# A change to a kernel

A Trainium2 kernel in raw Bass. Each change is traced through the code before it is run; then its result is given, and at the end why.

## The inputs

From the reference program:

~~~python
D_MODEL = 1024
BATCH = 1
SEQ = 1024
DEPTH = 2
N_MIXERS = 2
N_LRU_LAYERS = (DEPTH + N_MIXERS - 1) // N_MIXERS
N_RWKV_LAYERS = DEPTH // N_MIXERS
D_RNN = 1280
LRU_BLOCKS = 10
LRU_BLOCK = D_RNN // LRU_BLOCKS
CONV_WIDTH = 4
LRU_C = 8.0
LRU_MIN_RAD = 0.9
LRU_MAX_RAD = 0.999
RW_HEAD = 64
RW_HEADS = D_MODEL // RW_HEAD
LORA_DECAY = 64
LORA_AAA = 64
LORA_MV = 32
LORA_GATE = 160
N_SHIFT_MIX = 6
RW_GN_EPS = 64e-5
D_FF = ((8 * D_MODEL // 3 + 255) // 256) * 256
D_PLE = 256
RMS_EPS = 1e-6
_first_inputs = first_inputs
_narrow_inputs = first_inputs
DEPTH_2 = 1
CONV_WIDTH_2 = D_MODEL
CONV_SIZE = 31
SSM_WIDTH = D_MODEL // 2
SSM_GROUP = 16
SSM_GROUPS = SSM_WIDTH // SSM_GROUP
SSM_STATE = 64
DT_MIN = 0.001
DT_MAX = 0.1
LN_EPS = 1e-5
IN_SPLITS = (2 * CONV_WIDTH_2, CONV_WIDTH_2, SSM_WIDTH, SSM_WIDTH, D_MODEL, D_MODEL)
IN_WIDTH = sum(IN_SPLITS)
IN_OFFSETS = [int(v) for v in np.cumsum(IN_SPLITS)[:-1]]
_drawn_inputs = setup_inputs
def setup_inputs(seed=0):
    out = dict(first_inputs(seed))
    for name, value in second_inputs(seed + 1).items():
        if name != "x":
            out[name + "_2"] = value
    return out
def setup_inputs(seed=0):
    import zlib
    import numpy as np
    out = dict(_drawn_inputs(seed))
    spreads = {}
    factors = {'conv_b_2': 5.302,
     'conv_ln_gain_2': 3.648,
     'conv_ln_bias_2': 8.0,
     'ssm_lambda_re_2': 64.0,
     'ssm_lambda_im_2': 40.872,
     'ssm_log_dt_2': 44.208,
     'ssm_b_re_2': 57.296,
     'ssm_b_im_2': 58.672,
     'ssm_c_re_2': 58.928,
     'ssm_c_im_2': 56.64,
     'b_ssm_glu_2': 61.1,
     'post_norm_gain_2': 3.592}
    for name, (base, spread) in spreads.items():
        noise = np.random.default_rng([zlib.crc32(name.encode()), seed]).standard_normal(out[name].shape)
        drawn = base * np.exp(spread * noise) if base else spread * noise
        out[name] = jnp.asarray(drawn.astype(out[name].dtype))
    for name, factor in factors.items():
        out[name] = (out[name] * factor).astype(out[name].dtype)
    return out
~~~

## The kernel

This version passes the check below. Parts that the changes do not touch are left out, as marked.

~~~python
import numpy as np
import concourse.bass as bass
from concourse import mybir
from contextlib import ExitStack
P = 128
T = 1024
HALF = 512
D = 1024
DT = D // P
RNN = 1280
RT = RNN // P
FF = 2816
# ... lines 13 to 42 left out
CONSTS = ["ident", "mean", "heads"]
# ... lines 44 to 58 left out
def build(nc, A, out, stop=None, start=None):
# ... lines 60 to 63 left out
    with ctx:
# ... lines 65 to 125 left out
        def after(name, n):
            s = sig(name)
            return s.sem, s.at(n)
# ... lines 129 to 144 left out
        class Flow:
            def __init__(self):
                self.strips, self.turn_of = [], []
                self.loads, self.nth_load, self.raw, self.came, self.guard = [], {}, [], [], {}
# ... lines 149 to 151 left out
            def strip(self, w, kt, bank=None):
# ... lines 153 to 156 left out
                self.raw.append(wraw[j % 2][:, 0:kt * P].rearrange("p (k n) -> p k n", n=P))
# ... lines 158 to 160 left out
            def unit(self, raw, half, came):
                self.strips.append((None, half))
                self.raw.append(raw)
# ... lines 164 to 192 left out
            def hi(self, act, upto):
                while self.next_hi <= min(upto, len(self.strips) - 1):
# ... lines 195 to 200 left out
                    act.activation(self.slot(whi, n), self.raw[n], ACT.Copy).then_inc(*tick("w_hi"))
# ... lines 202 to 206 left out
            def one_lo(self, eng, n):
                eng.wait_ge(*after("w_hi", n + 1))
                eng.tensor_tensor(self.slot(wlo, n), self.raw[n], self.slot(whi, n).bitcast(fp32), ALU.subtract)\
# ... lines 210 to 311 left out
        class Fast:
            SLOT = (2, 3, 0, 1, 3, 4, 5)
            TURN = (0, 1, 2, 0, 2, 0, 0)
            def __init__(self, W, raw, e, s, hx, lx):
                self.W, self.raw, self.e, self.s, self.hx, self.lx = W, raw, e, s, hx, lx
                self.units, self.turns, self.half_of, self.source, self.before = [], [], [], [], None
            def quad(self, first, second, half, order=range(7)):
                W, q = self.W, len(self.units)
                if q == 0:
                    self.before = W.loads[-1]
# ... lines 322 to 328 left out
            def block(self, k, half):
                return self.raw[:, k, :, 0:half * P]
# ... lines 331 to 338 left out
            def sum1(self, dve, q):
# ... lines 340 to 342 left out
                dve.wait_ge(*after("w_lo", (self.units[q - 1][2] if q > 0 else self.before) + 1))
# ... lines 344 to 547 left out
        class FastFeed:
            FIRST = (0, 2, 1, 3, 4, 5, 6)
            def __init__(self, W, l, fast, X, Z, lr, room):
                self.W, self.l, self.fast, self.X, self.Z, self.lr = W, l, fast, X, Z, lr
                self.p, self.ph, self.pl_, self.gate, self.up, self.g = room
                w_in, w_out = A[f"ffn_in{l}"], A[f"ffn_out{l}"]
# ... lines 554 to 566 left out
                for at, half in FAST_GROUPS:
                    for h in range(2):
                        cols = slice(at * P, (at + 2 * half) * P)
                        fast.quad(w_out[4 * h:4 * h + 2, :, cols], w_out[4 * h + 2:4 * h + 4, :, cols], half)
# ... lines 571 to 584 left out
            def emit(self, block, tail, ahead=3):
                W, X, Z, fast, lr = self.W, self.X, self.Z, self.fast, self.lr
                at_gate, at_proj, inner, count = self.at_gate, self.at_proj, self.inner, self.count
                cap = at_proj[-1] + ahead
# ... lines 589 to 909 left out
        PAIRS = T // (2 * CHUNK)
# ... lines 911 to 923 left out
        class SsmPrepare:
# ... lines 925 to 1010 left out
            def on_vector(self, dve):
# ... lines 1012 to 1081 left out
                def turned(a, b):
                    if a == 0:
                        ch(dve.tensor_copy(rp[:, 0, 0, :], V["cs"]))
                        ch(dve.tensor_copy(rp[:, 0, 1, :], V["sn"]))
                    for i in range(a, b):
                        cmul(rp[:, i + 1, 0, :], rp[:, i + 1, 1, :], rp[:, i, 0, :], rp[:, i, 1, :], rp[:, i, 0, :], rp[:, i, 1, :],
                             V["t"], V["t2"])
# ... lines 1089 to 1143 left out
                turned(0, 9)
# ... lines 1145 to 1190 left out
        class TimeMixIn:
# ... lines 1192 to 1254 left out
            def emit(self, block, last_read):
# ... lines 1256 to 1261 left out
                heads = const[:, 2, :]
# ... lines 1263 to 1351 left out
                def _(pe):
# ... lines 1353 to 1359 left out
                    def sums(turn, src, name):
                        W.enter(pe, turn)
                        for h in range(2):
                            mm = pe.matmul(W.half(turn, h), heads, src[:, h * HALF:(h + 1) * HALF], start=True, stop=True)
# ... lines 1364 to 1568 left out
                def _(dve):
# ... lines 1570 to 1616 left out
                    def before(m):
# ... lines 1618 to 1683 left out
                    for m in range(2):
                        run_sums(m)
                        before(m)
                    finish(0)
                    for m in range(2, DT):
# ... lines 1689 to 1692 left out
                        if m < DT - 1:
                            before(m)
                            finish(m - 1)
                        else:
                            finish(m - 1)
                            before(m)
# ... lines 1699 to 1712 left out
        def first_layer():
            PART = (5, 5)
            with ExitStack() as c:
# ... lines 1716 to 1723 left out
                raw = at("hawk_y", [P, RT - 1, T], fp32, 72)
# ... lines 1725 to 1789 left out
                raw_y = [gates[1] if n == RT - 1 else raw[:, n, :] for n in range(RT)]
# ... lines 1791 to 2074 left out
                                            "gelu", "rec_lead")})
                    retire({"par_in": 16, "gain_in": 16, "const_in": 16, "gw_in_0": 16 * RT, "gw_in_1": 16 * RT, "prep": chain_n.pop(), "prep_exp": 1,
                            "prep_log": 1, "eps": 1, "conv": 4 * RT})
                    F.emit(block, tail, 0)
                    @block.vector
                    def _(dve):
                        dve.tensor_scalar(mu1[:, :], par[:, COL["rw_mu"]:COL["rw_mu"] + 6 * DT], -1.0, 1.0, ALU.mult, ALU.add)\
                           .then_inc(*tick("mu1"))
                        dve.tensor_scalar(ka1[:, :], par[:, COL["rw_k_a"]:COL["rw_k_a"] + DT], -1.0, 1.0, ALU.mult, ALU.add)\
                           .then_inc(*tick("mu1"))
                    M.emit(block, F.at_gate[-1])
                F.passed()
                fast.passed()
                Y.passed()
                M.passed()
                prepare.passed()
                tail.passed()
                W.passed()
                operands_passed(2)
        @stage
        def rwkv_scan(QD, pc, o, room):
            NC = T // CHUNK
            PAIRS = NC // 2
            LEVELS = 5
            RING = 4
            smask, slevel, sfirst, seye, ops, rt = room.mask, room.level, room.first, room.eye, room.ops, room.rt
            G, BK, UV, XX, Gx, NT, Wt = room.G, room.BK, room.UV, room.XX, room.Gx, room.NT, room.Wt
            AV, WA, S, grown, ys = room.AV, room.WA, room.S, room.grown, room.ys
            bank = [ps[b // 2][:, b % 2, :] for b in range(8)]
            eight = [b.rearrange("p (m t) -> p m t", m=DT) for b in bank]
            four = [b.rearrange("p (m t) -> p m t", m=4) for b in bank]
            AT, RTS, BT, KT, VT = range(5)
            TURNED = ((AT, VT), (BT, KT))
            def half(e):
                return slice(e * HEAD, (e + 1) * HEAD)
            def by_m(t):
                return t.unsqueeze(1).to_broadcast([P, DT, CHUNK])
            turn, incs = {}, []
# ... lines 2113 to 2120 stand in the diff
                claim(("raw", n), 3)
            def claim_time(p, z, y):
                for e in range(2):
                    claim(("time", p, z, y, e), 2)
            def claim_state(n):
                claim(("S", n))
                claim(("yu", n))
                claim(("ys", n))
            def claim_last(n):
                claim(("WA", n))
                claim(("AV", n))
            claim_score(0)
            claim_raw(0)
            claim_score(1)
            claim_raw(1)
            claim_time(0, 0, 0)
            claim_time(0, 0, 1)
            claim_time(0, 1, 0)
            for p in range(PAIRS + 1):
                n0, n1 = 2 * p - 2, 2 * p + 2
                if p > 0:
                    claim(("U", n0), 2)
                if p < PAIRS:
                    claim_time(p, 1, 1)
                if p > 0:
                    claim_state(n0)
# ... lines 2147 to 2159 stand in the diff
            def place(key):
                return 4 + turn[key] % RING
            def used(t):
                return sum(incs[t % RING:t:RING])
            def enter(pe, key):
                t = turn[key]
                if t >= RING:
                    pe.wait_ge(*after(f"ring_{t % RING}", used(t)))
            def out(key):
                return tick(f"ring_{turn[key] % RING}")
            def gone(key):
                t = turn[key]
                return after(f"ring_{t % RING}", used(t) + incs[t])
            def part_gone(key, n):
                t = turn[key]
                return after(f"ring_{t % RING}", used(t) + n)
            def order(n, l):
                return 2 * LEVELS * (n // 2) + 2 * l + n % 2
            def shorter(n, l):
                return 2 * (LEVELS - 1) * (n // 2) + 2 * l + n % 2
            with nc.Block() as block:
                @block.sync
                def _(sp):
                    def load(p):
                        sp.wait_ge(*after("pe_time", 4 * p))
                        for h in range(2):
                            sp.dma_start(ops[:, 4 * h:4 * h + 4, :, :].rearrange("p m j t -> p (m j t)"),
                                         QD[p, :, 4 * h:4 * h + 4, :, :].rearrange("p m j t -> p (m j t)"))\
                              .then_inc(*tick(f"ops_in_{h}", 16))
                    def load_rt(p):
                        if p >= 1:
                            sp.wait_ge(*after("pe_y", 2 * p))
                        sp.dma_start(rt[:, :, :], QD[p, :, :, RTS, :]).then_inc(*tick("rt_in", 16))
                    room.store_last(sp)
                    for name in KEPT[0:10]:
                        sp.wait_ge(*after(name, 0))
                    for p in range(PAIRS):
                        if p + 1 < PAIRS:
                            load(p + 1)
# ... lines 2199 to 2207 stand in the diff
                                    pe.wait_ge(*after("op_out_rr_0", 0))
                            else:
                                pe.wait_ge(*after(f"ops_in_{h}", 16 * (n // 2)))
                            for e in range(2):
                                enter(pe, ("score", n, h, e))
                            for m in range(4 * h, 4 * h + 4):
                                for z, src in enumerate((BT, KT)):
                                    for e in range(2):
                                        r = half(e if z == 0 else 1 - e)
                                        mm = pe.matmul(four[place(("score", n, h, e))][r, m - 4 * h, :].rearrange("p (j t) -> p j t", j=2),
                                                       x[half(e), m, src, :], x[half(e), m, AT:RTS + 1, :],
                                                       start=True, stop=True)
                            mm.then_inc(*tick("pe_score"))
                    def raw(n):
                        x = ops[:, :, :, (n % 2) * CHUNK:(n % 2 + 1) * CHUNK]
                        enter(pe, ("raw", n))
                        for m in range(DT):
                            for e in range(2):
                                mm = pe.matmul(eight[place(("raw", n))][half(e), m, :], x[half(e), m, BT, :], x[half(e), m, AT, :],
                                               start=True, stop=True)
# ... lines 2228 to 2233 stand in the diff
                            for e in range(2):
                                mm = pe.transpose(eight[place(("time", p, z, y, e))][:, m, :],
                                                  ops[half(e), m, TURNED[z][y], :], seye[half(e), :])
                        mm.then_inc(*tick("pe_time"))
                    def w_ready(n, l):
                        if l == 0:
                            pe.wait_ge(*after("sc_turned", 2 * n + 2))
                        else:
                            pe.wait_ge(*after("sc_XT", 2 * shorter(n, l - 1) + 2))
                        pe.wait_ge(*after("sc_NT", order(n, l) + 1))
                    def w_tile(n, l, m):
                        a = n % 2
                        for e in range(2):
                            mm = pe.matmul(eight[2 * a][half(e), m, :], NT[half(1 - e), a, (5 * (n // 2) + l) % 3, m, :],
                                           XX[half(1 - e), n % 4, 1, m, :], start=True, stop=True)
                        return mm
                    def x_tile(n, l, m):
                        a = n % 2
                        for e in range(2):
                            mm = pe.matmul(eight[2 * a + 1][half(e), m, :], Wt[half(e), a, m, :], XX[half(e), n % 4, 0, m, :],
                                           start=True, stop=True)
                        return mm
                    def w_beside(n, l, x=None, u=None):
                        if x is not None:
                            pe.wait_ge(*after("sc_W", order(*x) + 1))
                        w_ready(n, l)
                        if u is not None:
                            u_ready(u)
                        for m in range(DT):
                            w = w_tile(n, l, m)
                            if m == DT - 1:
                                w.then_inc(*tick("pe_W"))
                            if x is not None:
                                last_x = x_tile(*x, m)
                            if u is not None:
                                last_u = u_tile(u, m)
                        if x is not None:
                            last_x.then_inc(*tick("pe_XX"))
# ... lines 2272 to 2278 left out
                    def last(n):
                        a = n % 2
                        pe.wait_ge(*after("sc_XX", order(n, LEVELS - 1) + 1))
                        pe.wait_ge(*gone(("time", n // 2, 0, 1, 1)))
                        pe.wait_ge(*gone(("score", n, 1, 1)))
                        enter(pe, ("WA", n))
                        enter(pe, ("AV", n))
                        for m in range(DT):
                            for e in range(2):
                                pe.matmul(eight[place(("WA", n))][half(e), m, :], UV[half(e), n % 4, e, m, :],
                                          XX[half(e), n % 4, 0, m, :], start=True, stop=True)
                            for e in range(2):
                                mm = pe.matmul(eight[place(("AV", n))][half(e), m, :], G[half(1 - e), n % 4, e, m, 0:CHUNK],
                                               UV[half(1 - e), n % 4, e, m, :], start=True, stop=True)
                        mm.then_inc(*tick("pe_last"))
                    def u_ready(n):
                        pe.wait_ge(*gone(("AV", n)))
                        pe.wait_ge(*after("sc_S", n + 1))
                        enter(pe, ("U", n))
                    def u_tile(n, m):
                        a = n % 2
                        for e in range(2):
                            pe.matmul(eight[place(("U", n))][half(e), m, :], XX[half(e), n % 4, 0, m, :], AV[half(e), a, m, :],
                                      start=True, stop=False)
                        for e in range(2):
                            mm = pe.matmul(eight[place(("U", n))][half(e), m, :], WA[half(e), a, m, :], S[half(e), a, m, :],
                                           start=False, stop=True)
                        return mm
                    def u_step(n):
                        u_ready(n)
                        for m in range(DT):
                            mm = u_tile(n, m)
                        mm.then_inc(*tick("pe_U"))
                    def state(n):
                        a = n % 2
                        pe.wait_ge(*gone(("U", n)))
                        pe.wait_ge(*gone(("time", n // 2, 1, 1, 1)))
                        enter(pe, ("S", n))
                        for m in range(DT):
                            for e in range(2):
# ... lines 2319 to 2329 stand in the diff
                            for e in range(2):
                                mm = pe.matmul(eight[place(("ys", n))][half(e), m, :], S[half(e), a, m, :], rt[half(e), m, a * CHUNK:(a + 1) * CHUNK],
                                               start=True, stop=True)
                        mm.then_inc(*tick("pe_y"))
                    for n in range(2):
                        score(n)
                        raw(n)
                    in_time(0, 0, 0)
                    in_time(0, 0, 1)
                    in_time(0, 1, 0)
                    for p in range(PAIRS):
                        a, b, n0, n1 = 2 * p, 2 * p + 1, 2 * p - 2, 2 * p + 2
                        before, ahead = p > 0, p < PAIRS - 1
                        w_beside(a, 0, u=n0 if before else None)
                        in_time(p, 1, 1)
# ... lines 2345 to 2381 stand in the diff
                        act.wait_ge(*after("pe_W", order(n, l) + 1))
                        act.activation(Wt[:, n % 2, :, :], eight[2 * (n % 2)], ACT.Copy).then_inc(*tick("sc_W"))
                    def bx_out(n):
                        act.wait_ge(*part_gone(("raw", n), 1))
                        if n >= 2:
                            act.wait_ge(*after("sc_NT", order(n - 2, LEVELS - 1) + 1))
# ... lines 2388 to 2399 stand in the diff
                                   .then_inc(*out(("time", p, z, y, e)))
                    def last_out(n):
                        a = n % 2
                        act.wait_ge(*after("pe_last", n + 1))
                        if n >= 2:
                            act.wait_ge(*after("pe_U", n - 1))
                        act.activation(WA[:, a, :, :], eight[place(("WA", n))], ACT.Copy).then_inc(*out(("WA", n)))
                        act.activation(AV[:, a, :, :], eight[place(("AV", n))], ACT.Copy).then_inc(*out(("AV", n)))
                    def u_out(n):
                        act.wait_ge(*after("pe_U", n + 1))
                        act.activation(UV[half(1), n % 4, 1, :, :], eight[place(("U", n))][half(1), :, :], ACT.Copy)\
                           .then_inc(*out(("U", n)))
                    def y_out(n):
                        act.wait_ge(*after("pe_y", n + 1))
                        if n >= 1:
                            act.wait_ge(*gone(("yu", n - 1)))
                        act.activation(ys[:, :, :], eight[place(("ys", n))], ACT.Copy).then_inc(*out(("ys", n)))
                    bx_out(0)
                    bx_out(1)
                    time_out(0, 0, 0)
                    time_out(0, 0, 1)
                    time_out(0, 1, 0)
                    for name in ("op_out_ks_0", "op_out_ks_1", "op_out_ab_0", "op_out_ab_1"):
                        act.wait_ge(*after(name, 0))
                    for p in range(PAIRS):
                        a, b, n0, n1 = 2 * p, 2 * p + 1, 2 * p - 2, 2 * p + 2
                        before, ahead = p > 0, p < PAIRS - 1
# ... lines 2427 to 2457 stand in the diff
                        u_out(n)
                        y_out(n)
                @block.gpsimd
                def _(pl):
                    def eye(n):
                        pl.wait_ge(*part_gone(("raw", n), 1))
                        pl.tensor_tensor(XX[:, n % 4, 0, :, :], XX[:, n % 4, 0, :, :], by_m(seye[:, :]), ALU.add)\
                          .then_inc(*tick("sc_eye_added"))
                    def level(n, l):
                        k = 5 * (n // 2) + l
                        if k >= 3:
                            pl.wait_ge(*after("pe_W", order(n, l - 3) + 1 if l >= 3 else order(n - 2, l + 2) + 1))
                        pl.tensor_tensor(NT[:, n % 2, k % 3, :, :], Gx[:, n % 2, :, :], by_m(slevel[:, l, :]), ALU.mult)\
                          .then_inc(*tick("sc_NT"))
                    def ready(n):
                        pl.wait_ge(*gone(("raw", n)))
                    pl.wait_ge(*after("sc_const", 64))
                    for p in range(PAIRS):
                        pair, n1 = (2 * p, 2 * p + 1), 2 * p + 2
                        if p == 0:
                            for n in pair:
                                eye(n)
                                ready(n)
                                level(n, 0)
                            for l in (1, 2):
                                for n in pair:
                                    level(n, l)
                        for l in (3, 4):
                            for n in pair:
                                level(n, l)
                        if p < PAIRS - 1:
                            for n in (n1, n1 + 1):
                                eye(n)
                                ready(n)
                                level(n, 0)
                            for l in (1, 2):
                                for n in (n1, n1 + 1):
# ... lines 2495 to 2505 stand in the diff
                            for e in range(2):
                                dve.tensor_tensor(G[:, n % 4, e, 4 * h:4 * h + 4, :], four[place(("score", n, h, e))],
                                                  smask[:, :, :].rearrange("p a t -> p (a t)").unsqueeze(1).to_broadcast([P, 4, P]),
                                                  ALU.mult).then_inc(*out(("score", n, h, e)))
                    def raw_out(n):
                        dve.wait_ge(*after("pe_raw", n + 1))
                        if n >= 4:
                            dve.wait_ge(*after("pe_U", n - 3))
                        dve.tensor_tensor(XX[:, n % 4, 0, :, :], eight[place(("raw", n))], by_m(sfirst[:, :]), ALU.mult)\
                           .then_inc(*out(("raw", n)))
                    def turn_over(n, name):
                        for e in range(2):
                            dve.transpose(XX[half(1 - e), n % 4, 1, :, :].rearrange("p m t -> p (m t)"),
                                          XX[half(e), n % 4, 0, :, :].rearrange("p m t -> p (m t)")).then_inc(*tick(name))
                    def turned(n):
                        dve.wait_ge(*after("sc_eye_added", n + 1))
                        turn_over(n, "sc_turned")
                    def x_out(n, l):
                        k = order(n, l)
                        dve.wait_ge(*after("pe_XX", k + 1))
                        if l > 0:
                            dve.wait_ge(*after("sc_XX", order(n, l - 1) + 1))
                        dve.tensor_tensor(XX[:, n % 4, 0, :, :], eight[2 * (n % 2) + 1], XX[:, n % 4, 0, :, :], ALU.add).then_inc(*tick("sc_XX"))
                        if l < LEVELS - 1:
                            dve.wait_ge(*after("sc_XX", k + 1))
                            turn_over(n, "sc_XT")
                    def u_out(n):
                        dve.wait_ge(*after("pe_U", n + 1))
                        dve.tensor_copy(UV[half(0), n % 4, 0, :, :], eight[place(("U", n))][half(0), :, :]).then_inc(*out(("U", n)))
                    def state_out(n):
                        a = n % 2
                        dve.wait_ge(*after("pe_S", n + 1))
                        dve.wait_ge(*after("sc_S", n + 1))
                        dve.tensor_tensor(grown[:, :, :], eight[place(("S", n))], S[:, a, :, :], ALU.add).then_inc(*out(("S", n)))
                        dve.wait_ge(*gone(("S", n)))
                        if n >= 1:
                            dve.wait_ge(*after("pe_y", n))
                        dve.tensor_tensor(S[:, 1 - a, :, :], grown[:, :, :], pc[:, :, n:n + 1].to_broadcast([P, DT, HEAD]), ALU.mult)\
                           .then_inc(*tick("sc_S"))
                    def y_out(n):
                        dve.wait_ge(*after("pe_y", n + 1))
                        dve.wait_ge(*gone(("ys", n)))
                        dve.tensor_tensor(o[:, :, n * CHUNK:(n + 1) * CHUNK], eight[place(("yu", n))], ys[:, :, :], ALU.add)\
                           .then_inc(*out(("yu", n)))
                    dve.memset(S[:, 0, :, :], 0.0).then_inc(*tick("sc_S"))
                    dve.wait_ge(*after("sc_const", 64))
                    for n in range(2):
                        score_out(n)
                        raw_out(n)
                        turned(n)
                    for p in range(PAIRS):
                        a, b, n0, n1 = 2 * p, 2 * p + 1, 2 * p - 2, 2 * p + 2
                        before, ahead = p > 0, p < PAIRS - 1
                        if before:
                            u_out(n0)
# ... lines 2561 to 2592 stand in the diff
                        y_out(n)
            passed({"sc_const": 64, "scan_in_a": 16, "scan_in_b": 144})
            passed({"ops_in_0": 16 * (PAIRS - 1), "ops_in_1": 16 * (PAIRS - 1), "rt_in": 16 * PAIRS,
                    "pe_score": 2 * NC, "pe_time": 2 * NC, "sc_eye_added": NC, "sc_turned": 2 * NC,
                    "sc_XT": 2 * (LEVELS - 1) * NC})
            passed({f"ring_{b}": sum(incs[b::RING]) for b in range(RING)})
            passed({n: LEVELS * NC for n in ("pe_W", "pe_XX", "sc_W", "sc_NT", "sc_XX")})
            passed({n: NC for n in ("pe_raw", "pe_last", "pe_U", "pe_S", "pe_y")})
            passed({"sc_S": NC + 1})
        class TimeMixOut:
            def __init__(self, W, o, hi, lo, bn, rs, sq):
                self.W, self.o, self.hi, self.lo, self.bn, self.rs, self.sq = W, o, hi, lo, bn, rs, sq
                self.xs = [(hi[:, k, :], lo[:, k, :]) for k in range(DT)]
                self.vars = [W.extra(k % 2) for k in range(4)]
                self.sums = [W.extra(2 + k % 2) for k in range(DT)]
                self.vars += [W.extra(2 + k % 2) for k in range(4, DT)]
                self.at = [W.strip(A["rw_o"][m, :, :], DT) for m in range(2)]
                self.at += [W.strip(A["rw_o"][m, :, :], DT) for m in range(2, DT)]
            def emit(self, block, Y, fast):
                W, o, at = self.W, self.o, self.at
                heads = const[:, 2, :]
                @block.sync
                def _(sp):
                    def load(k):
                        if k >= 3:
                            sp.wait_ge(*after("ro_b", k - 2))
                        sp.dma_start(self.bn[:, k % 3, :], BN[k, :, :]).then_inc(*tick(f"ro_bn_in_{k % 3}", 16))
                    def back(k):
                        sp.wait_ge(*after("ro_gated", k + 1))
                        m = GATE_AT[k]
                        sp.dma_start(H[:, m, :], HS_[m, :, :]).then_inc(*tick("h_back_a" if k < 6 else "h_back_b", 16))
                    W.load(sp, at[0])
                    load(0)
                    W.load(sp, at[1])
                    for k in range(1, DT):
                        load(k)
                        if k == 2:
                            W.load(sp, at[3])
# ... lines 2631 to 2639 left out
                def _(pe):
                    def head_sum(turn, src, name):
                        W.enter(pe, turn)
                        for h in range(2):
                            mm = pe.matmul(W.half(turn, h), heads, src[:, h * HALF:(h + 1) * HALF], start=True, stop=True)
# ... lines 2645 to 3261 left out
        def ssm(U_, y, rs):
            HS = SC * SSM_H
            with ExitStack() as c:
# ... lines 3265 to 3279 left out
                with nc.Block() as block:
# ... lines 3281 to 3296 left out
                    def _(pe):
# ... lines 3298 to 3304 left out
                        def turned(k):
                            pe.wait_ge(*after("su_c", k + 1))
                            if k >= 1:
                                pe.wait_ge(*after("su_t", k))
                            for g in range(8):
                                mm = pe.transpose(ps[1][:, g // 4, (g % 4) * P:(g % 4 + 1) * P],
                                                  uc[:, k % 2, g, :, :].rearrange("p j h -> p (j h)"), ident)
                            mm.then_inc(*tick("pe_ut"))
# ... lines 3313 to 3362 left out
                        for k in range(SU):
                            if k + 1 < SU:
                                chunks(k + 1)
                            turned(k)
# ... lines 3367 to 3382 left out
                    def _(act):
                        def turned(k):
                            act.wait_ge(*after("pe_ut", k + 1))
                            act.activation(ut[:, 8 * k:8 * k + 8, :].rearrange("p g c -> p (g c)"), flat[1], ACT.Copy).then_inc(*tick("su_t"))
# ... lines 3387 to 3396 left out
                        turned(0)
                        turned(1)
                        states(0)
                        turned(2)
                        states(1)
                        turned(3)
# ... lines 3403 to 3516 left out
def square_constants():
# ... lines 3518 to 3521 left out
    c[CIX["heads"]] = i // HEAD == j // HEAD
# ... lines 3523 to 3584 left out
~~~

## The check

Each version is built for the chip and then run in the instruction-level simulator with its race detector on. The run must end, and the outputs must be finite and agree with the reference within bounds. A version can fail by a data race, a semaphore race, a deadlock, NaN or inf, wrong values, a read of memory that it has not written, or a refusal by the build. The simulator fills memory that was never written with NaN and refuses most reads of bytes that still belong to an earlier tile.

## Change 1, to the kernel above

~~~diff
--- before.py
+++ after.py
@@ -2113,8 +2113,8 @@
             def claim(key, by=1):
                 turn[key] = len(incs)
                 incs.append(by)
-            def claim_score(n):
-                for h in range(2):
+            def claim_score(n, halves=(0, 1)):
+                for h in halves:
                     for e in range(2):
                         claim(("score", n, h, e))
             def claim_raw(n):
@@ -2147,13 +2147,14 @@
                     claim(("U", n0 + 1), 2)
                     claim_state(n0 + 1)
                 if p < PAIRS - 1:
-                    claim_score(n1)
+                    claim_time(p + 1, 0, 0)
+                    claim_score(n1, (0,))
+                    claim_time(p + 1, 0, 1)
+                    claim_score(n1, (1,))
+                    claim_time(p + 1, 1, 0)
                     claim_raw(n1)
                     claim_score(n1 + 1)
                     claim_raw(n1 + 1)
-                    claim_time(p + 1, 0, 0)
-                    claim_time(p + 1, 0, 1)
-                    claim_time(p + 1, 1, 0)
                 if p < PAIRS:
                     claim_last(2 * p)
                     claim_last(2 * p + 1)
@@ -2199,9 +2200,9 @@
                         load_rt(p)
                 @block.tensor
                 def _(pe):
-                    def score(n):
+                    def score(n, halves=(0, 1)):
                         x = ops[:, :, :, (n % 2) * CHUNK:(n % 2 + 1) * CHUNK]
-                        for h in range(2):
+                        for h in halves:
                             if n < 2:
                                 pe.wait_ge(*(after("scan_in_a", 16) if h == 0 else after("scan_in_b", 144)))
                                 if h == 1:
@@ -2228,6 +2229,9 @@
                         mm.then_inc(*tick("pe_raw"))
                     def in_time(p, z, y):
                         pe.wait_ge(*after("sc_const", 64))
+                        if p >= 1:
+                            pe.wait_ge(*after("ops_in_0", 16 * p))
+                            pe.wait_ge(*after("ops_in_1", 16 * p))
                         for e in range(2):
                             enter(pe, ("time", p, z, y, e))
                         for m in range(DT):
@@ -2319,11 +2323,14 @@
                                 mm = pe.matmul(eight[place(("S", n))][half(e), m, :], BK[:, n % 4, e, m, :], UV[:, n % 4, e, m, :],
                                                start=True, stop=True)
                         mm.then_inc(*tick("pe_S"))
+                    def out_of_scores(n):
                         enter(pe, ("yu", n))
                         for m in range(DT):
                             for e in range(2):
                                 mm = pe.matmul(eight[place(("yu", n))][half(e), m, :], UV[:, n % 4, e, m, :],
                                                G[:, n % 4, e, m, CHUNK:2 * CHUNK], start=True, stop=True)
+                    def out_of_state(n):
+                        a = n % 2
                         enter(pe, ("ys", n))
                         pe.wait_ge(*after("rt_in", 16 * (n // 2 + 1)))
                         for m in range(DT):
@@ -2345,37 +2352,47 @@
                         w_beside(b, 0, x=(a, 0))
                         if before:
                             state(n0)
+                            out_of_scores(n0)
                         w_beside(a, 1, x=(b, 0))
                         if before:
+                            out_of_state(n0)
                             u_step(n0 + 1)
                         w_beside(b, 1, x=(a, 1))
                         if before:
                             state(n0 + 1)
+                            out_of_scores(n0 + 1)
                         w_beside(a, 2, x=(b, 1))
+                        if before:
+                            out_of_state(n0 + 1)
                         if ahead:
-                            score(n1)
+                            in_time(p + 1, 0, 0)
                         w_beside(b, 2, x=(a, 2))
                         if ahead:
-                            raw(n1)
+                            score(n1, (0,))
                         w_beside(a, 3, x=(b, 2))
                         if ahead:
-                            score(n1 + 1)
+                            in_time(p + 1, 0, 1)
                         w_beside(b, 3, x=(a, 3))
                         if ahead:
-                            raw(n1 + 1)
-                            in_time(p + 1, 0, 0)
+                            score(n1, (1,))
                         w_beside(a, 4, x=(b, 3))
                         if ahead:
-                            in_time(p + 1, 0, 1)
+                            in_time(p + 1, 1, 0)
+                            raw(n1)
                         w_beside(b, 4, x=(a, 4))
                         if ahead:
-                            in_time(p + 1, 1, 0)
+                            score(n1 + 1, (0,))
                         x_alone(b, 4)
+                        if ahead:
+                            score(n1 + 1, (1,))
+                            raw(n1 + 1)
                         last(a)
                         last(b)
                     for n in (NC - 2, NC - 1):
                         u_step(n)
                         state(n)
+                        out_of_scores(n)
+                        out_of_state(n)
                 @block.scalar
                 def _(act):
                     def w_out(n, l):
@@ -2388,12 +2405,12 @@
                         for e in range(2):
                             act.activation(Gx[half(1 - e), n % 2, :, :], eight[place(("raw", n))][half(e), :, :], ACT.Copy)\
                                .then_inc(*out(("raw", n)))
-                    def time_out(p, z, y):
+                    def time_out(p, z, y, heads=(0, 1)):
                         dst = (UV, BK)[z]
                         act.wait_ge(*after("pe_time", 4 * p + 2 * z + y + 1))
                         if p >= 2:
                             act.wait_ge(*after("pe_y", 2 * p - 2))
-                        for e in range(2):
+                        for e in heads:
                             for a in range(2):
                                 act.activation(dst[half(e if y == 0 else 1 - e), (2 * p + a) % 4, e, :, :],
                                                eight[place(("time", p, z, y, e))][half(a), :, :], ACT.Copy)\
@@ -2427,31 +2444,36 @@
                         w_out(a, 0)
                         if before:
                             u_out(n0)
-                        time_out(p, 1, 1)
+                        time_out(p, 1, 1, (0,))
                         w_out(b, 0)
+                        time_out(p, 1, 1, (1,))
+                        w_out(a, 1)
                         if before:
                             y_out(n0)
-                        w_out(a, 1)
-                        if before:
                             u_out(n0 + 1)
                         w_out(b, 1)
+                        w_out(a, 2)
                         if before:
                             y_out(n0 + 1)
-                        w_out(a, 2)
+                        if ahead:
+                            time_out(p + 1, 0, 0, (0,))
                         w_out(b, 2)
                         if ahead:
-                            bx_out(n1)
+                            time_out(p + 1, 0, 0, (1,))
                         w_out(a, 3)
+                        if ahead:
+                            time_out(p + 1, 0, 1, (0,))
                         w_out(b, 3)
                         if ahead:
-                            time_out(p + 1, 0, 0)
+                            time_out(p + 1, 0, 1, (1,))
                         w_out(a, 4)
                         if ahead:
-                            bx_out(n1 + 1)
-                            time_out(p + 1, 0, 1)
+                            time_out(p + 1, 1, 0, (0,))
                         w_out(b, 4)
                         if ahead:
-                            time_out(p + 1, 1, 0)
+                            time_out(p + 1, 1, 0, (1,))
+                            bx_out(n1)
+                            bx_out(n1 + 1)
                         last_out(a)
                         last_out(b)
                     for n in (NC - 2, NC - 1):
@@ -2495,11 +2517,11 @@
                                     level(n, l)
                 @block.vector
                 def _(dve):
-                    def score_out(n):
+                    def score_out(n, halves=(0, 1)):
                         if n == 3:
                             dve.wait_ge(*after("op_out_rr_1", 0))
                             dve.wait_ge(*after("op_out_vv_1", 0))
-                        for h in range(2):
+                        for h in halves:
                             dve.wait_ge(*after("pe_score", 2 * n + h + 1))
                             if n >= 4 and h == 0:
                                 dve.wait_ge(*after("pe_y", n - 3))
@@ -2561,32 +2583,35 @@
                         x_out(a, 0)
                         if before:
                             state_out(n0)
-                            y_out(n0)
                         x_out(b, 0)
                         if before:
+                            y_out(n0)
                             u_out(n0 + 1)
                         x_out(a, 1)
                         if before:
                             state_out(n0 + 1)
+                        x_out(b, 1)
+                        if before:
                             y_out(n0 + 1)
-                        x_out(b, 1)
-                        if ahead:
-                            score_out(n1)
                         x_out(a, 2)
                         if ahead:
-                            raw_out(n1)
+                            score_out(n1, (0,))
                         x_out(b, 2)
-                        if ahead:
-                            turned(n1)
-                            score_out(n1 + 1)
                         x_out(a, 3)
                         if ahead:
-                            raw_out(n1 + 1)
+                            score_out(n1, (1,))
                         x_out(b, 3)
                         if ahead:
+                            raw_out(n1)
+                        x_out(a, 4)
+                        if ahead:
+                            score_out(n1 + 1, (0,))
+                            turned(n1)
+                        x_out(b, 4)
+                        if ahead:
+                            score_out(n1 + 1, (1,))
+                            raw_out(n1 + 1)
                             turned(n1 + 1)
-                        x_out(a, 4)
-                        x_out(b, 4)
                     for n in (NC - 2, NC - 1):
                         u_out(n)
                         state_out(n)
~~~

### Trace

1. Hunks in order.
 - Claims: `claim_score` takes `halves`. For `p < PAIRS - 1` the ring order becomes time00, score(n1,h0), time01, score(n1,h1), time10, raw(n1), score(n1+1), raw(n1+1). This touches PSUM banks 4..7 and `ring_0..3`.
 - PE `score` takes `halves`.
 - `in_time` gains waits on `ops_in_0/1` at 16p.
 - The output step splits into `out_of_scores` (bank of yu) and `out_of_state` (bank of ys, `rt`, `pe_y`).
 - The PE loop is reordered.
 - ACT: `time_out` takes `heads`, and its loop is reordered.
 - DVE: `score_out` takes `halves`, and its loop is reordered.

2. Does the PE enter banks in claim order? Call the turns of a middle p: 1 U(n0); 2,3 time(p,1,1); 4 S; 5 yu; 6 ys; 7 U(n0+1); 8 S; 9 yu; 10 ys; 11,12 time00; 13,14 score(n1,h0); 15,16 time01; 17,18 score(n1,h1); 19,20 time10; 21 raw(n1); 22-25 score(n1+1); 26 raw(n1+1); 27-30 WA, AV, WA, AV. The PE code runs `w_beside(a,0,u=n0)`, `in_time(p,1,1)`, `state`+`out_of_scores`, `out_of_state`, `u_step`, `state`+`out_of_scores`, `out_of_state`, and then exactly 11..30. For p=0, turns 0..15 are the prologue, 16,17 are time(0,1,1), and 18 on follow the list. For the last p, 1..10 are followed by 27..30, then U,S,yu,ys twice, as the tail loop does. The orders agree.

3. Do the increments per turn still add up? Time has 2 per e (the loop over a), now in two calls with heads 0 and 1. Score has 1, raw has 1 (DVE) + 2 (ACT), and U has one from each of ACT and DVE. `enter` waits for all of turn t-4, so increments for one turn never mix with the previous one on that ring. `part_gone(("raw", n), 1)` can only be met by `raw_out`, since `bx_out` itself waits for it. The sums in `passed` are unchanged.

4. Could the first half of p close a cycle?
 - `w_beside(b,0)` needs `w_out(a,0)`, first on ACT.
 - S (4) needs old turn 30, yu (5) needs U(n0), and both are evacuated early.
 - `w_beside(a,1)` needs `w_out(b,0)` and sc_XT from `x_out(a,0)`.
 - `out_of_state(n0)` enters 6, needing 2: `time_out(p,1,1,(0,))`, which ACT does before `w_out(b,0)`.
 - `u_step(n0+1)` enters 7, needing 3: heads (1,), before `w_out(a,1)`. It also needs sc_S from `state_out(n0)`, which waits for `pe_y` n0 only, that is y(n0-1).
 - DVE `y_out(n0)` follows `x_out(b,0)`, whose pe_XX comes from `w_beside(a,1)`. It needs ACT `y_out(n0)`, which sits after `w_out(a,1)`, already issued by the PE.
 - S(n0+1) (8) needs 4 and yu (9) needs 5. DVE did both before `u_out(n0+1)`.
 - `out_of_state(n0+1)` (10) needs 6, ACT `y_out(n0)`.
 No cycle appears.

5. The second half.
 - 11, 12 need U(n0+1) and S(n0+1).
 - 13, 14 need yu and ys of n0+1: DVE `y_out(n0+1)` precedes `x_out(a,2)`, and ACT `y_out(n0+1)` follows `w_out(a,2)`, already produced.
 - 15, 16 need 11, 12. The head-1 copy follows `w_out(b,2)`, whose matmul precedes `score(n1,(0,))`.
 - 17, 18 need 13, 14: `score_out(n1,(0,))`, before `x_out(b,2)`.
 - 19, 20 need 15, 16, the latter after `w_out(b,3)`.
 - 21 needs 17: `score_out(n1,(1,))`, before `x_out(b,3)`.
 - 22 needs 18. 23 needs 19, before `w_out(b,4)`.
 - 24 needs 20, and 25 needs raw(n1) fully gone: `bx_out(n1)`, after `w_out(b,4)`. That copy depends on `w_beside(b,4)` only, so the PE has passed it.
 - 26 needs 22. 27..30 need 23..26, with `bx_out(n1+1)` ahead of `last_out(a)`.
 `turned(n1)` before `x_out(b,4)` needs only Pool's `eye(n1)`, which needs `raw_out(n1)` and earlier levels. `level(b,4)` waits for pe_W of (b,1). The order advances.

6. SP: does `in_time(p+1,0,0)` wait on something behind it? `load(p+1)` waits for `pe_time` 4(p+1), reached by `in_time(p,1,1)` at the start of trip p. Ahead of it SP has `load_rt(p-1)`, waiting for `pe_y` 2p-2, met in trip p-1. For p=0, load(1) waits for 4 and the first four `in_time` calls are loaded by scan_in, so the guard `if p >= 1` fits. Score and raw of pair p precede `in_time(p,1,1)` on the PE; the Trainium skill says matmuls complete in program order, so overwriting `ops` is safe. Only one load per `ops_in_h` is in flight, because the next follows a transpose that waited for 16p.

7. Slots reused modulo 4. `time_out(p+1,...)` writes UV and BK slots of n0 and n0+1. Its wait is `pe_y` 2(p+1)-2 = 2p, meaning y(n0+1) done, and `out_of_state` comes after all their readers. For p=0 slots 2,3 are new. `score_out(n1, h=0)` waits for `pe_y` n1-3 = 2p-1, covering y(n0); n1+1 waits for 2p. The h=1 call follows on the same DVE after the h=0 wait. `raw_out` waits for `pe_U` n-3, the U of n-4. All hold.

8. Does splitting y expose S, `ys` or G? `ys(n0)` reads S[a], rewritten only by `state_out(n0+1)`, which waits for `pe_y` n0+1. `out_of_scores(n)` reads UV after `gone(("U", n))` in `state`, immediately before it on the PE, with G covered by `last`'s wait on score(n,1,1). The definition of `a` was added to `out_of_state`; `out_of_scores` does not use `a`. The SBUF tile `ys` is guarded by `gone(("yu", n - 1))`.

9. Does splitting heads weaken `state`'s or `last`'s wait on head 1? Both wait for e=1, which is still the last copy, and ScalarE's queue is strict FIFO in the Trainium skill. Those copies belong to the previous trip or earlier. Every operand and bank shape is unchanged. U halves lie in different quadrants, and no two engines share another bank at once.

10. First pair: time_out(1,...) now precedes `score_out(3)`, whose `op_out_rr_1` and `op_out_vv_1` waits might once have covered it. SP waits for `KEPT[0:10]` before load(1), and `in_time(1,...)` waits for load(1); ACT also waits for ks and ab ahead of the loop. The contents of KEPT and room's layout are left out; on the printed lines nothing is exposed.

11. Weighing: bank order, increments, waits and slot reuse all close. The riskiest new access is `time_out(p+1,0,0)` into UV right after y of n0+1, closed by `act.wait_ge(*after("pe_y", 2 * p - 2))`. The next is the early transposes from `ops`, closed by the new `ops_in` waits. The forecast is a pass, with residual doubt over unseen aliasing in step 10.

Verdict before the run: it passes the check (chance of passing: 89 in 100).

### Result

The version passed the check. It also gave the right result on a Trainium2 chip.

## Why change 1 passed

A near version failed with a data race:

~~~text
RaceCondition: Single-core race (core 0)
READ(sc_ops_323) without proper synchronization with prior op WRITE(sc_ops_323) that updates signal44 to 27, but this READ only waited on signal44 >= 11. The prior op is SDMA packets on HWDGE queue of SP (qSPDynamicHW) engines 0,1,2,3,4,5,6,7,8,9,10,11,12,13,14,15 (#295 on engine 0).
Prior Instruction I-12735 :  SP DMACopy wait:S[signal59]>=15 out=[dt.float32@sc_ops_323_set:[[5120, 128], [1, 2560]]] in=[dt.float32@rw_arbkv_set+655360:[[5120, 128], [1, 2560]]] queue=qSPDynamicHW mode=Copy oob_is_err=True cce_op=AluOpType.bypass single_packet=False ant_dge_precooked=True  update:S[signal44]+=16
[cut]
~~~

From that version to this one:

~~~diff
--- before.py
+++ after.py
@@ -2230,4 +2230,7 @@
                     def in_time(p, z, y):
                         pe.wait_ge(*after("sc_const", 64))
+                        if p >= 1:
+                            pe.wait_ge(*after("ops_in_0", 16 * p))
+                            pe.wait_ge(*after("ops_in_1", 16 * p))
                         for e in range(2):
                             enter(pe, ("time", p, z, y, e))
~~~

The change makes `in_time(p + 1, 0, 0)` the first tensor-engine reader of the newly loaded `ops`. Before it, `score(n1)` came first. Its `pe.wait_ge(*after(f"ops_in_{h}", 16 * (n // 2)))`, run for both halves, also protected the transposes behind it on the same queue. In the new order the first `score(n1, (0,))` comes after that transpose, so its wait is too late. `in_time` reads all eight `m`, so it needs both halves. The added waits on `ops_in_0` and `ops_in_1` at `16 * p` supply them; `if p >= 1` fits because pair 0 is covered by the `scan_in` waits of `score`.

The near version lacks exactly these lines. Its message shows a DMA write of `sc_ops` that brings signal44 to 27, while the read waited only for 11, one increment of 16 short. The source offset 655360 equals 128 times 5120 and the run is 2560 long, so the write is likely `load(1)` with h = 0. The reader is not named; likely it is a transpose of `in_time(1, 0, 0)`.

The deciding rule is the Trainium skill's: DMA data has landed only once its full semaphore increment arrives, so the read must be ordered after that arrival, here by the tensor engine's own wait for that count. That a matching count was not waited for comes from the message.

The trace in hindsight. The forecast was right. Step 11 names the early transposes from `ops` and the `ops_in` waits that close them, though only as second risk. Step 6 proves those waits cannot hang and that one load per semaphore is in flight, but does not say that `score` formerly supplied the wait.

One loose statement: step 4 says `state_out(n0)` "waits for `pe_y` n0 only". It also waits for `pe_S` and `sc_S` at n0+1 and for `gone(("S", n))`. `state(n0)` has been issued by then, so the conclusion stands. Step 5's "depends on `w_beside(b,4)` only" is too narrow if it is read of `bx_out(n1)`: that call also waits for `raw_out(n1)`, through `part_gone(("raw", n), 1)`, and for `sc_NT` of `level(a,4)`. Neither waits for anything that the PE issues after `w_beside(b,4)`, so the order still advances.

The 30 turns per middle trip, the slot waits and the pe_time count recount correctly. Step 10 rested on the left-out `KEPT` and room layout; the simulator pass found no exposure there, and the chip run gave the right result.

To carry over. When a PE read of DMA-loaded data is moved ahead of the instruction that carried the wait for that load, check that the new first reader waits for the full count of every part it reads.
